# A change to a kernel

A Trainium2 kernel in Tile. Each change is traced through the code before it is run; then its result is given, and at the end why.

## The reference

~~~python
import numpy as np
def setup_inputs():
    batch, n_heads, seq, head_dim = 8, 12, 1024, 64
    return {
        "attn_weights": np.random.randn(batch, n_heads, seq, seq).astype(np.float32),
        "v": np.random.randn(batch, n_heads, seq, head_dim).astype(np.float32),
    }
def reference(attn_weights: np.ndarray, v: np.ndarray) -> np.ndarray:
    return np.einsum('bhqs,bhsd->bhqd', attn_weights, v).astype(np.float32)
import numpy as _np_drawn
_drawn = setup_inputs
def setup_inputs():
    _np_drawn.random.seed(5946337)
    return _drawn()
~~~

## The kernel

This version passes the check below.

~~~python
from contextlib import ExitStack
import concourse.bass as bass
import concourse.tile as tile
from concourse import bass_utils, mybir
from concourse.bass import ds, ts
from concourse._compat import with_exitstack
@with_exitstack
def kernel_body(
    ctx: ExitStack,
    tc: tile.TileContext,
    attn_weights: bass.AP,
    v: bass.AP,
    out: bass.AP,
):
    nc = tc.nc
    fp32 = mybir.dt.float32
    bf16 = mybir.dt.bfloat16
    B, H, Q, S = attn_weights.shape
    D = v.shape[-1]
    NH = B * H
    NP = NH // 2
    P = 128
    HP = P // 2
    G = Q // HP
    GH = G // 2
    KW = S // (2 * P)
    SB = S // P
    VH = 4
    VP = P // VH
    VB = S // VP // SB
    NV = NH // VH
    LH = 6
    LAST = [(0, 3), (3, 3), (6, 3), (9, 3)]
    DIRECT = [(12, 2), (14, 1), (15, 1)]
    chunks_of = {NP - 2: [(0, GH), (GH, GH)], NP - 1: LAST + DIRECT}
    attn_p = attn_weights.rearrange("b (hp two) (p g) s -> (b hp) (two p) (g s)", two=2, p=HP, g=G)
    out_p = out.rearrange("b (hp two) (p g) d -> (b hp) (two p) g d", two=2, p=HP, g=G)
    v_g = v.rearrange("b (hq four) (p r) d -> (b hq) (four p) (r d)", four=VH, p=VP)
    const_pool = ctx.enter_context(tc.tile_pool(name="const", bufs=1))
    abf_pool = ctx.enter_context(tc.tile_pool(name="abf", bufs=3))
    at_pool = ctx.enter_context(tc.tile_pool(name="at", bufs=2))
    vr_pool = ctx.enter_context(tc.tile_pool(name="vr", bufs=2))
    vbf_pool = ctx.enter_context(tc.tile_pool(name="vbf", bufs=4))
    ot_pool = ctx.enter_context(tc.tile_pool(name="ot", bufs=2))
    o_pool = ctx.enter_context(tc.tile_pool(name="op", bufs=3))
    pt_pool = ctx.enter_context(tc.tile_pool(name="pt", bufs=4, space=bass.MemoryType.PSUM))
    po_pool = ctx.enter_context(tc.tile_pool(name="po", bufs=2, space=bass.MemoryType.PSUM))
    px_pool = ctx.enter_context(tc.tile_pool(name="px", bufs=2, space=bass.MemoryType.PSUM))
    ident = const_pool.tile([P, P], fp32)
    spread = const_pool.tile([P, VB, P], bf16)
    def constants():
        nc.vector.memset(ident, 0.0)
        nc.gpsimd.affine_select(
            out=ident,
            in_=ident,
            compare_op=mybir.AluOpType.not_equal,
            fill=1.0,
            base=0,
            pattern=[[-1, P]],
            channel_multiplier=1,
        )
        nc.vector.memset(spread, 0.0)
        for h in range(VH):
            nc.gpsimd.affine_select(
                out=spread[ds(h * VP, VP)],
                in_=spread[ds(h * VP, VP)],
                compare_op=mybir.AluOpType.not_equal,
                fill=1.0,
                base=0,
                pattern=[[1, VB], [-1, P]],
                channel_multiplier=VB,
            )
    abf_of = {}
    vr_of = {}
    vbf_of = {}
    def load_attn(ip):
        abf = abf_pool.tile([P, G, S], bf16)
        abf_of[ip] = abf
        for g0, gn in chunks_of.get(ip, [(0, G)]):
            nc.gpsimd.dma_start(
                out=abf[:, ds(g0, gn)].rearrange("p g s -> p (g s)"),
                in_=attn_p[ip][:, ds(g0 * S, gn * S)],
            )
    def load_first_v():
        v32 = const_pool.tile([P, VB, SB * D], fp32)
        nc.sync.dma_start(out=v32.rearrange("p b x -> p (b x)"), in_=v_g[0])
        vr = vr_pool.tile([P, VB, SB * D], bf16)
        vr_of[0] = vr
        nc.vector.tensor_copy(out=vr, in_=v32)
    def load_v(iv):
        vr = vr_pool.tile([P, VB, SB * D], bf16)
        vr_of[iv] = vr
        nc.gpsimd.dma_start(out=vr.rearrange("p b x -> p (b x)"), in_=v_g[iv])
    def spread_v(iv):
        vr = vr_of.pop(iv)
        for h in range(VH):
            if h % 2 == 0:
                vbf = vbf_pool.tile([P, SB, 2, D], bf16)
                vbf_of[VH // 2 * iv + h // 2] = vbf
            px = px_pool.tile([P, SB * D], fp32)
            rows = ds(h * VP, VP)
            for b in range(VB):
                nc.tensor.matmul(
                    out=px,
                    lhsT=spread[rows, b],
                    rhs=vr[rows, b],
                    start=(b == 0),
                    stop=(b == VB - 1),
                )
            copy = nc.vector.tensor_copy if h % 2 == 0 else nc.scalar.copy
            copy(out=vbf[:, :, h % 2], in_=px.rearrange("p (k d) -> p k d", k=SB))
    def transpose_g(abf, at, g):
        pt = pt_pool.tile([P, KW, P], fp32)
        words = abf[:, g].bitcast(fp32).rearrange("p (c k) -> p k c", k=KW)
        for k in range(KW):
            nc.tensor.matmul(
                out=pt[:, k],
                lhsT=words[:, k],
                rhs=ident,
                is_transpose=True,
                start=(k == 0),
                stop=(k == KW - 1),
            )
        copy = nc.vector.tensor_copy if g % 2 == 0 else nc.scalar.copy
        copy(
            out=at[:, g].rearrange("c k j two -> c (k j two)"),
            in_=pt.rearrange("c k j -> c (k j)").bitcast(bf16),
        )
    def multiply(at, vbf, po, h, half, j0, g0, gn):
        n = 0
        for kw in range(KW):
            for par in range(2):
                nc.tensor.matmul(
                    out=po[h][ds(half * D, D), ds(j0 * HP, gn * HP)],
                    lhsT=vbf[:, 2 * kw + par, h],
                    rhs=at[:, ds(g0, gn), kw, ds(h * HP, HP), par],
                    start=(n == 0),
                    stop=(n == SB - 1),
                )
                n += 1
    def to_sbuf(po, ot, j0, jn):
        for h in range(2):
            copy = nc.vector.tensor_copy if h == 0 else nc.scalar.copy
            copy(
                out=ot[:, ds(j0, jn), h],
                in_=po[h][:, ds(j0 * HP, jn * HP)].rearrange("p (j q) -> p j q", j=jn),
            )
    def transpose_back(ot, o_halves, j0, jn):
        px = px_pool.tile([P, jn, P], fp32)
        for j in range(jn):
            nc.tensor.matmul(
                out=px[:, j],
                lhsT=ot[:, j0 + j].rearrange("p h q -> p (h q)"),
                rhs=ident,
                is_transpose=True,
                start=(j == 0),
                stop=(j == jn - 1),
            )
        nc.scalar.copy(
            out=o_halves[:, :, ds(j0, jn)].rearrange("p half j d -> p j half d"),
            in_=px.rearrange("p j (half d) -> p j half d", half=2),
        )
    def pair(ip):
        abf = abf_of.pop(ip)
        at = at_pool.tile([P, G, KW, P, 2], bf16)
        vbf = vbf_of.pop(ip)
        po = [po_pool.tile([P, GH * HP], fp32, name="po") for h in range(2)]
        ot = ot_pool.tile([P, GH, 2, HP], fp32)
        osb = o_pool.tile([P, G, D], fp32)
        o_halves = osb.rearrange("p (half j) d -> p half j d", half=2)
        halves = ip in chunks_of
        for half in range(2):
            for g in range(half * GH, (half + 1) * GH):
                transpose_g(abf, at, g)
            if halves:
                for h in range(2):
                    multiply(at, vbf, po, h, half, 0, half * GH, GH)
        load_ahead(ip)
        if not halves:
            for h in range(2):
                for half in range(2):
                    multiply(at, vbf, po, h, half, 0, half * GH, GH)
        to_sbuf(po, ot, 0, GH)
        if ip % 2 == 0 and ip // 2 + 1 < NV:
            spread_v(ip // 2 + 1)
        for j0 in (0, 4):
            transpose_back(ot, o_halves, j0, 4)
        nc.sync.dma_start(
            out=out_p[ip].rearrange("p g d -> p (g d)"),
            in_=osb.rearrange("p g d -> p (g d)"),
        )
    def last_pair(ip):
        abf = abf_of.pop(ip)
        at = at_pool.tile([P, G, KW, P, 2], bf16)
        vbf = vbf_of.pop(ip)
        po = [po_pool.tile([P, GH * HP], fp32, name="po") for h in range(2)]
        ot = ot_pool.tile([P, GH, 2, HP], fp32)
        osb = o_pool.tile([P, G, D], fp32)
        o_halves = osb[:, : 2 * LH].rearrange("p (half j) d -> p half j d", half=2)
        out_halves = out_p[ip][:, : 2 * LH].rearrange("p (half j) d -> p half j d", half=2)
        for g0, gn in LAST:
            for g in range(g0, g0 + gn):
                transpose_g(abf, at, g)
            half, j0 = divmod(g0, LH)
            for h in range(2):
                multiply(at, vbf, po, h, half, j0, g0, gn)
            if half:
                to_sbuf(po, ot, j0, gn)
                transpose_back(ot, o_halves, j0, gn)
                nc.sync.dma_start(
                    out=out_halves[:, :, ds(j0, gn)], in_=o_halves[:, :, ds(j0, gn)]
                )
        for g0, gn in DIRECT:
            px = px_pool.tile([P, gn, 2, D], fp32)
            for g in range(g0, g0 + gn):
                transpose_g(abf, at, g)
            for g in range(g0, g0 + gn):
                n = 0
                for kw in range(KW):
                    for par in range(2):
                        nc.tensor.matmul(
                            out=px[:, g - g0].rearrange("p h d -> p (h d)"),
                            lhsT=at[:, g, kw, :, par],
                            rhs=vbf[:, 2 * kw + par].rearrange("p h d -> p (h d)"),
                            start=(n == 0),
                            stop=(n == SB - 1),
                        )
                        n += 1
            for h in range(2):
                copy = nc.vector.tensor_copy if h == 0 else nc.scalar.copy
                rows = ds(h * HP, HP)
                copy(out=osb[rows, ds(g0, gn)], in_=px[rows, :, h])
            if g0 != 14:
                first = min(g0, 14)
                n = g0 + gn - first
                nc.sync.dma_start(out=out_p[ip][:, ds(first, n)], in_=osb[:, ds(first, n)])
    def load_ahead(ip):
        nxt = ip + 3
        if nxt < NP:
            if nxt % 2 == 1 and (nxt + 1) // 2 < NV:
                load_v((nxt + 1) // 2)
            load_attn(nxt)
    load_attn(0)
    load_first_v()
    constants()
    load_v(1)
    load_attn(1)
    load_attn(2)
    spread_v(0)
    for ip in range(NP - 1):
        pair(ip)
    last_pair(NP - 1)
_INS = ['attn_weights', 'v']
_OUTS = [((8, 12, 1024, 64), 'float32')]
def kernel(**inputs):
    import numpy as _np
    import concourse.bacc as _bacc
    import concourse.tile as _tile
    from concourse import mybir as _mybir
    from concourse.bass_utils import run_bass_kernel_spmd as _run
    nc = _bacc.Bacc("TRN2", target_bir_lowering=False, num_devices=1)
    arrays, args = {}, []
    for name in _INS:
        a = _np.ascontiguousarray(inputs[name])
        if a.dtype.kind in "iu":
            a = a.astype(_np.int64)
        arrays[f"in_{name}_dram"] = a
        args.append(nc.dram_tensor(f"in_{name}_dram", a.shape, _mybir.dt.from_np(a.dtype), kind="ExternalInput").ap())
    for i, (shape, dtype) in enumerate(_OUTS):
        dt = _mybir.dt.from_np(_np.dtype(dtype))
        args.append(nc.dram_tensor(f"out_{i}_dram", shape, dt, kind="ExternalOutput").ap())
    with _tile.TileContext(nc) as tc:
        kernel_body(tc, *args)
    r = _run(nc, [arrays], core_ids=[0])
    got = tuple(r.results[0][f"out_{i}_dram"] for i in range(len(_OUTS)))
    return got[0]
~~~

## The check

Each version is built for the chip and then run in the instruction-level simulator with its race detector on. The run must end, and the outputs must be finite and agree with the reference within bounds. A version can fail by a data race, a semaphore race, a deadlock, NaN or inf, wrong values, a read of memory that it has not written, or a refusal by the build. The simulator fills memory that was never written with NaN and refuses most reads of bytes that still belong to an earlier tile. Tile gives a tile its slot at its first write; tiles of one tag take their slots in the order in which the code first writes them, while other ready work may be reordered; a deadlock over slots is found when the kernel is built.

## Change 1, to the kernel above

~~~diff
--- before.py
+++ after.py
@@ -15,6 +15,7 @@
     nc = tc.nc
     fp32 = mybir.dt.float32
     bf16 = mybir.dt.bfloat16
+    PE = mybir.EngineType.PE
     B, H, Q, S = attn_weights.shape
     D = v.shape[-1]
     NH = B * H
@@ -29,28 +30,315 @@
     VP = P // VH
     VB = S // VP // SB
     NV = NH // VH
-    LH = 6
-    LAST = [(0, 3), (3, 3), (6, 3), (9, 3)]
-    DIRECT = [(12, 2), (14, 1), (15, 1)]
-    chunks_of = {NP - 2: [(0, GH), (GH, GH)], NP - 1: LAST + DIRECT}
+    DIRECT = NP - 3
+    LOOPED = DIRECT - 1
+    HELD = 9
+    NO = HELD + 3
+    pieces_of = {
+        NP - 4: [(0, GH), (GH, GH)],
+        NP - 3: [(0, GH), (GH, GH)],
+        NP - 2: [(0, 4), (4, 4), (8, 4), (12, 4)],
+        NP - 1: [(0, 4), (4, 4), (8, 4), (12, 2), (14, 1), (15, 1)],
+    }
+    groups_of = {p: [(0, 4), (4, 4), (8, 4), (12, 4)] for p in range(DIRECT, NP - 1)}
+    groups_of[NP - 1] = [(0, 4), (4, 4), (8, 4), (12, 2), (14, 2)]
+    last_stores = {4: (0, 8), 8: (8, 4), 12: (12, 2), 14: (14, 2)}
     attn_p = attn_weights.rearrange("b (hp two) (p g) s -> (b hp) (two p) (g s)", two=2, p=HP, g=G)
     out_p = out.rearrange("b (hp two) (p g) d -> (b hp) (two p) g d", two=2, p=HP, g=G)
     v_g = v.rearrange("b (hq four) (p r) d -> (b hq) (four p) (r d)", four=VH, p=VP)
-    const_pool = ctx.enter_context(tc.tile_pool(name="const", bufs=1))
-    abf_pool = ctx.enter_context(tc.tile_pool(name="abf", bufs=3))
-    at_pool = ctx.enter_context(tc.tile_pool(name="at", bufs=2))
-    vr_pool = ctx.enter_context(tc.tile_pool(name="vr", bufs=2))
-    vbf_pool = ctx.enter_context(tc.tile_pool(name="vbf", bufs=4))
-    ot_pool = ctx.enter_context(tc.tile_pool(name="ot", bufs=2))
-    o_pool = ctx.enter_context(tc.tile_pool(name="op", bufs=3))
-    pt_pool = ctx.enter_context(tc.tile_pool(name="pt", bufs=4, space=bass.MemoryType.PSUM))
-    po_pool = ctx.enter_context(tc.tile_pool(name="po", bufs=2, space=bass.MemoryType.PSUM))
-    px_pool = ctx.enter_context(tc.tile_pool(name="px", bufs=2, space=bass.MemoryType.PSUM))
-    ident = const_pool.tile([P, P], fp32)
-    spread = const_pool.tile([P, VB, P], bf16)
-    def constants():
-        nc.vector.memset(ident, 0.0)
-        nc.gpsimd.affine_select(
+    def on_dve(g):
+        return g % 8 in (0, 2, 4, 5, 7)
+    def sem(name):
+        return tc.alloc_semaphore(name)
+    def count_of(g):
+        return sum(on_dve(x) == on_dve(g) for x in range(g + 1))
+    PER_DVE = sum(on_dve(g) for g in range(G))
+    PER_ACT = G - PER_DVE
+    with tc.tile_critical(no_gpsimd_drain=True):
+        sb = lambda name, shape, dt: nc.alloc_sbuf_tensor(name, shape, dt).ap()
+        ident = sb("ident", [P, P], fp32)
+        spread = sb("spread", [P, VB, P], bf16)
+        abf = [sb(f"abf{i}", [P, G, S], bf16) for i in range(2)]
+        at = sb("at", [P, G, KW, P, 2], bf16)
+        v32 = sb("v32", [P, VB, SB * D], fp32)
+        vr = sb("vr", [P, VB, SB * D], bf16)
+        vr_last = sb("vr_last", [P, VB, SB * D], bf16)
+        vbf = [sb(f"vbf{i}", [P, SB, 2, D], bf16) for i in range(2)]
+        ot = sb("ot", [P, GH, 2, HP], fp32)
+        osb = [sb(f"osb{i}", [P, G, D], fp32) for i in range(NO)]
+        bank = [nc.alloc_psum_tensor(f"bank{i}", [P, 512], fp32).ap() for i in range(8)]
+        pt = [b.rearrange("p (k j) -> p k j", k=KW) for b in bank[:4]]
+        po = bank[4:6]
+        px = bank[6:8]
+        s_abf = [sem(f"s_abf{i}") for i in range(2)]
+        s_piece = {(p, n): sem(f"s_piece{p}_{n}") for p in pieces_of for n in range(len(pieces_of[p]))}
+        s_v0, s_v, s_vlast = sem("s_v0"), sem("s_v"), sem("s_vlast")
+        s_osb = [sem(f"s_osb{i}") for i in range(NO)]
+        s_end = sem("s_end")
+        s_t = {True: sem("s_t_dve"), False: sem("s_t_act")}
+        s_sp = [sem("s_sp_dve"), sem("s_sp_act")]
+        s_m = [sem("s_m_dve"), sem("s_m_act")]
+        s_back, s_x = sem("s_back"), sem("s_x")
+        s_cp = [[sem(f"s_cp{i}_{g}") for g in range(G - 4)] for i in range(2)]
+        s_vbf = [[sem(f"s_vbf{i}_{h}") for h in range(2)] for i in range(2)]
+        s_ot = [[sem(f"s_ot{i}_{h}") for h in range(2)] for i in range(2)]
+        s_c = {True: sem("s_c_dve"), False: sem("s_c_act")}
+        s_out, s_od, s_oa = sem("s_out"), sem("s_od"), sem("s_oa")
+        s_memset, s_const, s_vcast = sem("s_memset"), sem("s_const"), sem("s_vcast")
+        def vr_of(p):
+            return vr_last if p // 2 == NV - 1 else vr
+        pe = nc.tensor
+        def transpose_g(a, g):
+            words = a[:, g].bitcast(fp32).rearrange("p (c k) -> p k c", k=KW)
+            for k in range(KW):
+                last = pe.matmul(
+                    out=pt[g % 4][:, k],
+                    lhsT=words[:, k],
+                    rhs=ident,
+                    is_transpose=True,
+                    start=(k == 0),
+                    stop=(k == KW - 1),
+                )
+            last.then_inc(s_t[on_dve(g)])
+        def spread_v(i, source):
+            for h in range(2):
+                rows = ds((2 * i + h) * VP, VP)
+                for b in range(VB):
+                    last = pe.matmul(
+                        out=po[h],
+                        lhsT=spread[rows, b],
+                        rhs=source[rows, b],
+                        start=(b == 0),
+                        stop=(b == VB - 1),
+                    )
+                last.then_inc(s_sp[h])
+        def transpose_back():
+            for n in range(2):
+                for j in range(4):
+                    last = pe.matmul(
+                        out=px[n][:, ds(j * P, P)],
+                        lhsT=ot[:, 4 * n + j].rearrange("p h q -> p (h q)"),
+                        rhs=ident,
+                        is_transpose=True,
+                        start=(j == 0),
+                        stop=(j == 3),
+                    )
+                last.then_inc(s_back)
+        def multiply(i):
+            for h in range(2):
+                for half in range(2):
+                    n = 0
+                    for kw in range(KW):
+                        for par in range(2):
+                            last = pe.matmul(
+                                out=po[h][ds(half * D, D)],
+                                lhsT=vbf[i][:, 2 * kw + par, h],
+                                rhs=at[:, ds(half * GH, GH), kw, ds(h * HP, HP), par],
+                                start=(n == 0),
+                                stop=(n == SB - 1),
+                            )
+                            n += 1
+                last.then_inc(s_m[h])
+        def pe_pair(i, n, before, waits, wait_v, first=False):
+            for g in range(G):
+                if g in waits:
+                    pe.wait_ge(*waits[g])
+                if g >= 4:
+                    pe.wait_ge(s_cp[i][g - 4], n)
+                transpose_g(abf[i], g)
+            if not first:
+                for h in range(2):
+                    pe.wait_ge(s_ot[1 - i][h], before)
+            if wait_v is not None:
+                pe.wait_ge(*wait_v)
+            spread_v(i, vr)
+            if not first:
+                transpose_back()
+            for h in range(2):
+                pe.wait_ge(s_vbf[i][h], n)
+            multiply(i)
+        def pe_direct(p):
+            i = p % 2
+            starts = {g0: n for n, (g0, gn) in enumerate(pieces_of[p])}
+            ends = {g0 + gn - 1: g0 for g0, gn in groups_of[p]}
+            base = (p - DIRECT) * len(groups_of[DIRECT])
+            def mul(g):
+                k = [n for n, (g0, gn) in enumerate(groups_of[p]) if g0 <= g < g0 + gn][0]
+                g0, gn = groups_of[p][k]
+                x = px[(base + k) % 2].rearrange("p (g e) -> p g e", g=4)
+                if g == g0 and base + k >= 2:
+                    pe.wait_ge(s_od, base + k - 1)
+                    pe.wait_ge(s_oa, base + k - 1)
+                if g == 0:
+                    for h in range(2):
+                        pe.wait_ge(s_vbf[i][h], p // 2 + 1)
+                copied = (p - DIRECT) * (PER_DVE if on_dve(g) else PER_ACT) + count_of(g)
+                pe.wait_ge(s_c[on_dve(g)], copied)
+                n = 0
+                for kw in range(KW):
+                    for par in range(2):
+                        last = pe.matmul(
+                            out=x[:, g - g0],
+                            lhsT=at[:, g, kw, :, par],
+                            rhs=vbf[i][:, 2 * kw + par].rearrange("p h d -> p (h d)"),
+                            start=(n == 0),
+                            stop=(n == SB - 1),
+                        )
+                        n += 1
+                if g == g0 + gn - 1:
+                    last.then_inc(s_x)
+            done = 0
+            for g in range(G):
+                if g in starts:
+                    if g % 4 == 0:
+                        while done < g:
+                            mul(done)
+                            done += 1
+                    pe.wait_ge(s_piece[p, starts[g]], 16)
+                if p > DIRECT or g >= 4:
+                    q, x = (p, g - 4) if g >= 4 else (p - 1, g + G - 4)
+                    copied = (q - DIRECT) * (PER_DVE if on_dve(x) else PER_ACT) + count_of(x)
+                    pe.wait_ge(s_c[on_dve(x)], copied)
+                transpose_g(abf[i], g)
+                if g == 3:
+                    if p == DIRECT:
+                        for h in range(2):
+                            pe.wait_ge(s_ot[1 - i][h], (p - 1) // 2 + 1)
+                    elif p == NP - 2:
+                        pe.wait_ge(s_vlast, 16)
+                    spread_v(i, vr_of(p))
+                    if p == DIRECT:
+                        transpose_back()
+                if g - done >= 2 and g >= 3:
+                    mul(done)
+                    done += 1
+            while done < G:
+                mul(done)
+                done += 1
+        def piece_waits(p):
+            return {g0: (s_piece[p, n], 16) for n, (g0, gn) in enumerate(pieces_of[p])}
+        pe.wait_ge(s_const, 1 + VH)
+        pe_pair(0, 1, 0, {0: (s_abf[0], 16)}, (s_vcast, 1), first=True)
+        pe_pair(1, 1, 1, {0: (s_abf[1], 16)}, None)
+        with nc.Fori(1, LOOPED // 2, 1, engines=(PE,)) as it:
+            n = pe.snap(it + 1)
+            loaded = pe.snap(it * 16)
+            twice = pe.snap(loaded + 16)
+            pe_pair(0, n, it, {0: (s_abf[0], twice)}, (s_v, loaded))
+            pe_pair(1, n, n, {0: (s_abf[1], twice)}, None)
+        for p in range(LOOPED, DIRECT):
+            wait_v = (s_v, 16 * (p // 2)) if p % 2 == 0 else None
+            pe_pair(p % 2, p // 2 + 1, (p - 1) // 2 + 1, piece_waits(p), wait_v)
+        for p in range(DIRECT, NP):
+            pe_direct(p)
+        def copies_of_pair(p, dve):
+            eng = nc.vector if dve else nc.scalar
+            copy = nc.vector.tensor_copy if dve else nc.scalar.copy
+            per = PER_DVE if dve else PER_ACT
+            h = 0 if dve else 1
+            i = p % 2
+            def spread_copy():
+                eng.wait_ge(s_sp[h], p + 1)
+                copy(
+                    out=vbf[i][:, :, h], in_=po[h].rearrange("p (k d) -> p k d", k=SB)
+                ).then_inc(s_vbf[i][h])
+            def out_copy(n):
+                g0, gn = groups_of[p][n]
+                k = (p - DIRECT) * len(groups_of[DIRECT]) + n
+                eng.wait_ge(s_x, k + 1)
+                if n == 0:
+                    free_osb(eng, p)
+                rows = ds(h * HP, HP)
+                x = px[k % 2].rearrange("p (g e) -> p g e", g=4)
+                copy(
+                    out=osb[p % NO][rows, ds(g0, gn)], in_=x[rows, ds(0, gn), ds(h * D, D)]
+                ).then_inc(s_od if dve else s_oa)
+            direct = p >= DIRECT
+            groups = groups_of[p] if direct else []
+            given = 0
+            for g in range(G):
+                while direct and given < len(groups) and sum(groups[given]) <= (g if g % 4 == 0 else g - 2):
+                    out_copy(given)
+                    given += 1
+                if on_dve(g) == dve:
+                    eng.wait_ge(s_t[dve], p * per + count_of(g))
+                    ins = copy(
+                        out=at[:, g].rearrange("c k j two -> c (k j two)"),
+                        in_=bank[g % 4].bitcast(bf16),
+                    )
+                    if direct:
+                        ins.then_inc(s_c[dve])
+                    elif g < G - 4:
+                        ins.then_inc(s_cp[i][g])
+                if direct and g == 3:
+                    spread_copy()
+                    if p == DIRECT and not dve:
+                        back_copies(p - 1)
+            if not direct:
+                spread_copy()
+            while given < len(groups):
+                out_copy(given)
+                given += 1
+        def free_osb(eng, p):
+            if p >= NO:
+                eng.wait_ge(s_osb[p % NO], 16 * (p // NO))
+        def back_copies(p):
+            halves = osb[p % NO].rearrange("p (half j) d -> p half j d", half=2)
+            free_osb(nc.scalar, p)
+            for n in range(2):
+                nc.scalar.wait_ge(s_back, 2 * p + n + 1)
+                last = nc.scalar.copy(
+                    out=halves[:, :, ds(4 * n, 4)].rearrange("p half j d -> p j half d"),
+                    in_=px[n].rearrange("p (j half d) -> p j half d", half=2, d=D),
+                )
+            last.then_inc(s_out)
+        def ot_copy(p, h):
+            eng = nc.vector if h == 0 else nc.scalar
+            copy = nc.vector.tensor_copy if h == 0 else nc.scalar.copy
+            eng.wait_ge(s_m[h], p + 1)
+            copy(
+                out=ot[:, :, h], in_=po[h].rearrange("p (j q) -> p j q", j=GH)
+            ).then_inc(s_ot[p % 2][h])
+        nc.vector.memset(ident, 0.0).then_inc(s_memset)
+        nc.vector.memset(spread, 0.0).then_inc(s_memset)
+        nc.vector.wait_ge(s_v0, 16)
+        nc.vector.tensor_copy(out=vr, in_=v32).then_inc(s_vcast)
+        for p in range(NP):
+            copies_of_pair(p, True)
+            if p < DIRECT:
+                ot_copy(p, 0)
+        for p in range(NP):
+            copies_of_pair(p, False)
+            if 0 < p < DIRECT:
+                back_copies(p - 1)
+            if p < DIRECT:
+                ot_copy(p, 1)
+        pool = nc.gpsimd
+        def load_attn(p):
+            for n, (g0, gn) in enumerate(pieces_of.get(p, [(0, G)])):
+                pool.dma_start(
+                    out=abf[p % 2][:, ds(g0, gn)].rearrange("p g s -> p (g s)"),
+                    in_=attn_p[p][:, ds(g0 * S, gn * S)],
+                ).then_inc(s_piece[p, n] if p in pieces_of else s_abf[p % 2], 16)
+        def load_v(iv):
+            pool.dma_start(
+                out=vr_of(2 * iv).rearrange("p b x -> p (b x)"), in_=v_g[iv]
+            ).then_inc(s_v if iv < NV - 1 else s_vlast, 16)
+        def store(p):
+            if p < DIRECT:
+                pool.wait_ge(s_out, p + 1)
+            else:
+                for s in (s_od, s_oa):
+                    pool.wait_ge(s, (p - DIRECT + 1) * len(groups_of[DIRECT]))
+            pool.dma_start(
+                out=out_p[p].rearrange("p g d -> p (g d)"),
+                in_=osb[p % NO].rearrange("p g d -> p (g d)"),
+                single_packet=True,
+            ).then_inc(s_osb[p % NO], 16)
+        load_attn(0)
+        load_attn(1)
+        pool.wait_ge(s_memset, 2)
+        pool.affine_select(
             out=ident,
             in_=ident,
             compare_op=mybir.AluOpType.not_equal,
@@ -58,10 +346,10 @@
             base=0,
             pattern=[[-1, P]],
             channel_multiplier=1,
-        )
-        nc.vector.memset(spread, 0.0)
+        ).then_inc(s_const)
         for h in range(VH):
-            nc.gpsimd.affine_select(
+            pool.wait_ge(s_const, h + 1)
+            pool.affine_select(
                 out=spread[ds(h * VP, VP)],
                 in_=spread[ds(h * VP, VP)],
                 compare_op=mybir.AluOpType.not_equal,
@@ -69,187 +357,33 @@
                 base=0,
                 pattern=[[1, VB], [-1, P]],
                 channel_multiplier=VB,
-            )
-    abf_of = {}
-    vr_of = {}
-    vbf_of = {}
-    def load_attn(ip):
-        abf = abf_pool.tile([P, G, S], bf16)
-        abf_of[ip] = abf
-        for g0, gn in chunks_of.get(ip, [(0, G)]):
-            nc.gpsimd.dma_start(
-                out=abf[:, ds(g0, gn)].rearrange("p g s -> p (g s)"),
-                in_=attn_p[ip][:, ds(g0 * S, gn * S)],
-            )
-    def load_first_v():
-        v32 = const_pool.tile([P, VB, SB * D], fp32)
-        nc.sync.dma_start(out=v32.rearrange("p b x -> p (b x)"), in_=v_g[0])
-        vr = vr_pool.tile([P, VB, SB * D], bf16)
-        vr_of[0] = vr
-        nc.vector.tensor_copy(out=vr, in_=v32)
-    def load_v(iv):
-        vr = vr_pool.tile([P, VB, SB * D], bf16)
-        vr_of[iv] = vr
-        nc.gpsimd.dma_start(out=vr.rearrange("p b x -> p (b x)"), in_=v_g[iv])
-    def spread_v(iv):
-        vr = vr_of.pop(iv)
-        for h in range(VH):
-            if h % 2 == 0:
-                vbf = vbf_pool.tile([P, SB, 2, D], bf16)
-                vbf_of[VH // 2 * iv + h // 2] = vbf
-            px = px_pool.tile([P, SB * D], fp32)
-            rows = ds(h * VP, VP)
-            for b in range(VB):
-                nc.tensor.matmul(
-                    out=px,
-                    lhsT=spread[rows, b],
-                    rhs=vr[rows, b],
-                    start=(b == 0),
-                    stop=(b == VB - 1),
-                )
-            copy = nc.vector.tensor_copy if h % 2 == 0 else nc.scalar.copy
-            copy(out=vbf[:, :, h % 2], in_=px.rearrange("p (k d) -> p k d", k=SB))
-    def transpose_g(abf, at, g):
-        pt = pt_pool.tile([P, KW, P], fp32)
-        words = abf[:, g].bitcast(fp32).rearrange("p (c k) -> p k c", k=KW)
-        for k in range(KW):
-            nc.tensor.matmul(
-                out=pt[:, k],
-                lhsT=words[:, k],
-                rhs=ident,
-                is_transpose=True,
-                start=(k == 0),
-                stop=(k == KW - 1),
-            )
-        copy = nc.vector.tensor_copy if g % 2 == 0 else nc.scalar.copy
-        copy(
-            out=at[:, g].rearrange("c k j two -> c (k j two)"),
-            in_=pt.rearrange("c k j -> c (k j)").bitcast(bf16),
-        )
-    def multiply(at, vbf, po, h, half, j0, g0, gn):
-        n = 0
-        for kw in range(KW):
-            for par in range(2):
-                nc.tensor.matmul(
-                    out=po[h][ds(half * D, D), ds(j0 * HP, gn * HP)],
-                    lhsT=vbf[:, 2 * kw + par, h],
-                    rhs=at[:, ds(g0, gn), kw, ds(h * HP, HP), par],
-                    start=(n == 0),
-                    stop=(n == SB - 1),
-                )
-                n += 1
-    def to_sbuf(po, ot, j0, jn):
-        for h in range(2):
-            copy = nc.vector.tensor_copy if h == 0 else nc.scalar.copy
-            copy(
-                out=ot[:, ds(j0, jn), h],
-                in_=po[h][:, ds(j0 * HP, jn * HP)].rearrange("p (j q) -> p j q", j=jn),
-            )
-    def transpose_back(ot, o_halves, j0, jn):
-        px = px_pool.tile([P, jn, P], fp32)
-        for j in range(jn):
-            nc.tensor.matmul(
-                out=px[:, j],
-                lhsT=ot[:, j0 + j].rearrange("p h q -> p (h q)"),
-                rhs=ident,
-                is_transpose=True,
-                start=(j == 0),
-                stop=(j == jn - 1),
-            )
-        nc.scalar.copy(
-            out=o_halves[:, :, ds(j0, jn)].rearrange("p half j d -> p j half d"),
-            in_=px.rearrange("p j (half d) -> p j half d", half=2),
-        )
-    def pair(ip):
-        abf = abf_of.pop(ip)
-        at = at_pool.tile([P, G, KW, P, 2], bf16)
-        vbf = vbf_of.pop(ip)
-        po = [po_pool.tile([P, GH * HP], fp32, name="po") for h in range(2)]
-        ot = ot_pool.tile([P, GH, 2, HP], fp32)
-        osb = o_pool.tile([P, G, D], fp32)
-        o_halves = osb.rearrange("p (half j) d -> p half j d", half=2)
-        halves = ip in chunks_of
-        for half in range(2):
-            for g in range(half * GH, (half + 1) * GH):
-                transpose_g(abf, at, g)
-            if halves:
-                for h in range(2):
-                    multiply(at, vbf, po, h, half, 0, half * GH, GH)
-        load_ahead(ip)
-        if not halves:
-            for h in range(2):
-                for half in range(2):
-                    multiply(at, vbf, po, h, half, 0, half * GH, GH)
-        to_sbuf(po, ot, 0, GH)
-        if ip % 2 == 0 and ip // 2 + 1 < NV:
-            spread_v(ip // 2 + 1)
-        for j0 in (0, 4):
-            transpose_back(ot, o_halves, j0, 4)
-        nc.sync.dma_start(
-            out=out_p[ip].rearrange("p g d -> p (g d)"),
-            in_=osb.rearrange("p g d -> p (g d)"),
-        )
-    def last_pair(ip):
-        abf = abf_of.pop(ip)
-        at = at_pool.tile([P, G, KW, P, 2], bf16)
-        vbf = vbf_of.pop(ip)
-        po = [po_pool.tile([P, GH * HP], fp32, name="po") for h in range(2)]
-        ot = ot_pool.tile([P, GH, 2, HP], fp32)
-        osb = o_pool.tile([P, G, D], fp32)
-        o_halves = osb[:, : 2 * LH].rearrange("p (half j) d -> p half j d", half=2)
-        out_halves = out_p[ip][:, : 2 * LH].rearrange("p (half j) d -> p half j d", half=2)
-        for g0, gn in LAST:
-            for g in range(g0, g0 + gn):
-                transpose_g(abf, at, g)
-            half, j0 = divmod(g0, LH)
-            for h in range(2):
-                multiply(at, vbf, po, h, half, j0, g0, gn)
-            if half:
-                to_sbuf(po, ot, j0, gn)
-                transpose_back(ot, o_halves, j0, gn)
+            ).then_inc(s_const)
+        HELD_FROM = NP - 1 - HELD
+        for p in range(NP - 2):
+            pool.wait_ge(s_t[True], (p + 1) * PER_DVE)
+            if p % 2 == 1 and (p + 1) // 2 < NV:
+                iv = (p + 1) // 2
+                if iv < NV - 1:
+                    pool.wait_ge(s_sp[1], p + 1)
+                load_v(iv)
+            load_attn(p + 2)
+            if 0 < p <= HELD_FROM:
+                store(p - 1)
+        for p in range(HELD_FROM, NP - 1):
+            store(p)
+        nc.sync.dma_start(out=v32.rearrange("p b x -> p (b x)"), in_=v_g[0]).then_inc(s_v0, 16)
+        base = (NP - 1 - DIRECT) * len(groups_of[DIRECT])
+        for k, (g0, gn) in enumerate(groups_of[NP - 1]):
+            if g0 in last_stores:
+                for s in (s_od, s_oa):
+                    nc.sync.wait_ge(s, base + k + 1)
+                gs = ds(*last_stores[g0])
                 nc.sync.dma_start(
-                    out=out_halves[:, :, ds(j0, gn)], in_=o_halves[:, :, ds(j0, gn)]
-                )
-        for g0, gn in DIRECT:
-            px = px_pool.tile([P, gn, 2, D], fp32)
-            for g in range(g0, g0 + gn):
-                transpose_g(abf, at, g)
-            for g in range(g0, g0 + gn):
-                n = 0
-                for kw in range(KW):
-                    for par in range(2):
-                        nc.tensor.matmul(
-                            out=px[:, g - g0].rearrange("p h d -> p (h d)"),
-                            lhsT=at[:, g, kw, :, par],
-                            rhs=vbf[:, 2 * kw + par].rearrange("p h d -> p (h d)"),
-                            start=(n == 0),
-                            stop=(n == SB - 1),
-                        )
-                        n += 1
-            for h in range(2):
-                copy = nc.vector.tensor_copy if h == 0 else nc.scalar.copy
-                rows = ds(h * HP, HP)
-                copy(out=osb[rows, ds(g0, gn)], in_=px[rows, :, h])
-            if g0 != 14:
-                first = min(g0, 14)
-                n = g0 + gn - first
-                nc.sync.dma_start(out=out_p[ip][:, ds(first, n)], in_=osb[:, ds(first, n)])
-    def load_ahead(ip):
-        nxt = ip + 3
-        if nxt < NP:
-            if nxt % 2 == 1 and (nxt + 1) // 2 < NV:
-                load_v((nxt + 1) // 2)
-            load_attn(nxt)
-    load_attn(0)
-    load_first_v()
-    constants()
-    load_v(1)
-    load_attn(1)
-    load_attn(2)
-    spread_v(0)
-    for ip in range(NP - 1):
-        pair(ip)
-    last_pair(NP - 1)
+                    out=out_p[NP - 1][:, gs], in_=osb[(NP - 1) % NO][:, gs]
+                ).then_inc(s_end, 16)
+        for p in range(NP - 1 - NO, NP - 1):
+            nc.sync.wait_ge(s_osb[p % NO], 16 * (p // NO + 1))
+        nc.sync.wait_ge(s_end, 16 * len(last_stores))
 _INS = ['attn_weights', 'v']
 _OUTS = [((8, 12, 1024, 64), 'float32')]
 def kernel(**inputs):
~~~

### Trace

1. The diff, hunk by hunk.
- Constants: DIRECT=45, LOOPED=44, HELD=9, NO=12; `pieces_of` for pairs 44 to 47, `groups_of` for 45 to 47. (NP=48, G=16, KW=4, VB=4, NV=24.)
- Pools become fixed buffers in one `tile_critical`: two `abf`, one `at`, `vr`, `vr_last`, two `vbf`, one `ot`, twelve `osb`, and 8 PSUM banks: `pt` 0-3, `po` 4-5, `px` 6-7.
- Every semaphore is now by hand: `s_abf`, `s_piece`, `s_t`, `s_sp`, `s_m`, `s_back`, `s_cp`, `s_vbf`, `s_ot`, `s_c`, `s_out`, `s_x`, `s_od`, `s_oa` and others.
- PE stream: pairs 0 and 1, a loop over pairs 2 to 43, pair 44 unrolled, `pe_direct` for 45 to 47.
- DVE and ACT streams: `copies_of_pair`, `back_copies`, `ot_copy`. Pool and SP streams: loads, constants, stores.

2. Space. Per partition: 512 + 1024 + 65536 + 32768 + 8192 + 4096 + 4096 + 4096 + 4096 + 49152 = 173568 bytes, about 169.5 KiB, under the roughly 208 KiB usable. PSUM uses exactly 8 banks. This closes.

3. `abf`. Is a buffer overwritten before its transposes end? Pool waits `s_t[True]` at `(p + 1) * PER_DVE`, with PER_DVE=10. Group 15 has 15 % 8 = 7, so it counts on DVE and is the pair's last increment. The Trainium skill's TensorE page says matmuls start and end in program order, so all 16 groups of pair p have been read. Full loads: pair 2 waits `twice` = 32, pair 42 (it=21) waits 352 = 22 loads. Only one load per semaphore is in flight. This closes.

4. `vr`. Pair 0 waits `s_vcast`. `load_v(1)` waits `s_sp[1]` >= 2, after pair 1's spread. Pair 2 waits `s_v` >= 16, pair 44 waits 352 = 22 loads. Pair 45 uses `vr` (45 // 2 = 22); pairs 46 and 47 use `vr_last`, guarded by `s_vlast`. This closes.

5. `at` and `pt` in `pe_pair`. Groups 4 to 15 wait `s_cp[i][g - 4]` >= n, which covers copies of groups 0 to 11. Groups 12 to 15 have no such semaphore; are they ordered before `multiply`? The wait is `s_vbf[i][h]` >= n, and `spread_copy()` follows all `at` copies on each engine's FIFO. So copies precede the multiply and the next pair's transposes. A copy of pair p+1 waits `s_t`, raised after the multiply of p. This closes.

6. `po`, pair p: spread, copy to `vbf`, multiply, `ot_copy`. The spread waits `s_ot[1 - i][h]`: pair 2 needs `s_ot[1]` >= 1 (pair 1), pair 43 needs `s_ot[0]` >= 22, pair 44 needs `s_ot[1]` >= 22 (pairs 1 to 43). Multiply waits `s_vbf`. This closes.

7. `px` in the ordinary pairs. `transpose_back` in pair p writes `px` with pair p-1; the previous readers are `back_copies(p-2)`. ACT's order is `copies_of_pair(p - 1, False)`, `back_copies(p - 2)`, `ot_copy(p - 1, 1)`. PE waits `s_ot[1 - i][1]` for pair p-1 before the spread, and that increment follows `back_copies(p-2)`. So for pairs through 44 `px` is free when rewritten. This closes through `ot_copy`, placed last on ACT.

8. `px` at the switch, pair 45. PE order at g=3: waits `s_ot[0][h]` >= 23, `spread_v(1, vr)`, then `transpose_back()` writing `px[0]` and `px[1]`, raising `s_back` to 89 and 90. Next comes `if g - done >= 2 and g >= 3: mul(done)`; 3 - 0 >= 2, so `mul(0)` runs at once. With base=0 and k=0, it uses `x = px[(base + k) % 2]`, that is `px[0]`, the bank just filled with pair 44's transposed output.

9. What makes `mul(0)` wait for ACT to empty `px[0]`? The guard is `if g == g0 and base + k >= 2:`, false at 0. Then `s_vbf[1][0]` and `s_vbf[1][1]` >= 23, then `s_c[True]` >= 1 (DVE's copy of group 0). ACT's order in pair 45 is: copies of groups 1 and 3, `spread_copy()` raising `s_vbf[1][1]`, and only then `back_copies(p - 1)`, which waits `s_back` >= 89 and reads `px[0]`. So the last ACT increment that PE awaits comes before the read of `px[0]`.

10. Could a later wait on ACT rescue it? `mul(0)`'s eight matmuls follow directly after the waits of step 9. Later: `mul(1)` waits `s_c[False]` >= 1 (group 1), `mul(3)` >= 2 (group 3), both before `back_copies` on ACT. The wait on group 6, the first ACT `at` copy after `back_copies`, comes from `mul(6)` or from transpose g=10, both later. `s_out` is awaited only by Pool. `mul(4)` takes K=1 and `px[1]` with the guard again false, and it waits only `s_c[True]`, group 4's DVE copy.

11. Does that DVE copy bring order for `px[1]`? DVE's `out_copy(0)` precedes group 4's copy and waits `s_x` >= 1, raised by PE's `mul(3)`. That chain contains no ACT event after `back_copies`. So `px[1]` is equally unordered.

12. Overlap in time. Once ACT's spread copy ends, PE may start `mul(0)` while ACT starts a 512-column read of bank 6. Both touch the same bank and the same quadrants (all 128 partitions). The PSUM page of the Trainium skill says such a pair from two engines is not arbitrated: it is a collision, and the reader gets wrong data. It is also a plain write after read with no order.

13. Remaining places. Reuse K >= 2: PE waits `s_od` and `s_oa` >= K-1, which are the copies of group K-2; sound. `out_copy` splits partitions 0-63 and 64-127 between DVE and ACT, different quadrants; sound. Direct progress: at g=4 DVE waits `s_x` >= 1 while PE needs only copies 0 to 3 to reach `mul(3)` at g=6; no cycle. `osb`: pair 12 waits `s_osb[0]` >= 16, pair 47 waits the store of pair 35, which precedes the held stores (38 onward). Constants: Pool waits `s_memset` >= 2, PE waits `s_const` >= 5.

14. Weighing. The counts, space and ordinary pairs hold. The first fault met is `px[0]` in pair 45: ACT's `back_copies(44)` read and PE's `mul(0)` write are joined by no wait, on every schedule, because `s_vbf[1][1]` is raised before the read. Wrong values in pair 44's output could follow, but the race detector should meet the access first. The forecast is a data race on a PSUM bank.

Verdict before the run: it fails with a data race (chance of passing: 5 in 100).

### Result

The version failed with a data race.

~~~text
PsumBankConflict: PSUM bank conflict (core 0): PE WRITE(bank6) and the earlier Activation READ(bank6) both use PSUM bank 6, partitions 0-31, and nothing orders them: the earlier instruction is Activation instruction #452 and engine PE is only synchronized with Activation instructions through #451.
Prior Instruction I-3568 : ACT TensorCopy wait:S[s_back]>=89 out=[dt.float32@osb8_set:[[1024, 128], [64, 4], [512, 2], [1, 64]]] in=[dt.float32@bank6_set:[[512, 128], [1, 512]]] 
Current Instruction I-748 :  PE Matmult wait:S[s_c_dve]>=1 out=[dt.float32@bank6_set:[[512, 128], [1, 128]]] in=[dt.bfloat16@vbf1_set:[[1024, 128], [1, 128]], dt.bfloat16@at_set:[[16384, 128], [2, 128]]] start_tensor_calc=True stop_tensor_calc=False tile_size=(128, 128) tile_position=(0, 0) 
~~~

## Trying a fix

Step 9 found it: I-3568 is ACT's `back_copies(44)` read of bank6 after `s_back` >= 89, and I-748 is PE's first matmul of `mul(0)`, waiting `s_c_dve` >= 1. PE needs `s_out` >= 45 before either `px` bank is reused; this also covers step 11's `px[1]`.

~~~diff
--- before.py
+++ after.py
@@ -173,4 +173,6 @@
                     for h in range(2):
                         pe.wait_ge(s_vbf[i][h], p // 2 + 1)
+                    if p == DIRECT:
+                        pe.wait_ge(s_out, DIRECT)
                 copied = (p - DIRECT) * (PER_DVE if on_dve(g) else PER_ACT) + count_of(g)
                 pe.wait_ge(s_c[on_dve(g)], copied)
~~~

`s_out` rises once per `back_copies`, on its second copy, so pairs 0 to 44 give exactly 45 and both banks are then read. No cycle appears: `transpose_back()` raises `s_back` to 90 before the wait, and `free_osb` for pair 44 needs only the store of pair 32. No space is added. The remaining risk is a second fault in the direct pairs or the final stores that this race hid; their counts hold in a recount. Chance of passing: 88 in 100.

The patched version passed the check.

The patched version passed, which confirms the missing order before `mul(0)`; it was not run on a chip. The wait cures the fault and covers `px[1]` too, though no run tested that bank alone. It holds slightly more than `px[0]` needs: `s_out` rises only after the copy out of `px[1]`, so `mul(0)` to `mul(3)` give up their overlap with that second copy. The rest of the change stands.

## Why change 1 failed

The rule that decides the case comes from the message: one bank, shared partitions, two engines and no order between them. Before the change both uses were separate tiles of `px_pool`, which Tile ordered.

The Trainium skill's PSUM page says the hardware does not arbitrate such a pair, so on a chip, whenever they overlap, the read could return wrong data and the run end with a collision error (not run).

The trace in hindsight. The forecast was right. Step 9 decided it, by placing ACT's `s_vbf[1][1]` increment before the read of `px[0]`.

Step 13 is false in "PE needs only copies 0 to 3 to reach `mul(3)`": PE also needs `s_ot[0][h]` >= 23 and both `s_vbf[1][h]` >= 23. On both engines the spread copy stands before `out_copy(0)` in the code, so no cycle follows.

The second pair, `px[1]` in steps 10 and 11, follows from the code but was not reported. The patched version's pass also supports the counts and space that steps 2 to 7 closed, as far as the simulator goes.

To carry over. Where a hand-synchronised kernel changes phase and a PSUM bank passes to a new writer, check that the first writes are ordered after the old phase's last reader, by a wait of their own or through a chain of waits, since a guard such as `base + k >= 2` counts only the new phase's uses.
